# A change to a kernel

A Trainium2 kernel in Tile. Each change is traced through the code before it is run; then its result is given, and at the end why.

## The inputs

From the reference program:

~~~python
D_MODEL = 1024
BATCH = 1
SEQ = 256
DEPTH = 1
CTX_LEN = 256
GRID_W = 64
EPS = 1e-6
ML_WIDTH = D_MODEL // 2
ML_HEADS = 4
ML_HEAD_DIM = ML_WIDTH // ML_HEADS
ML_CHUNK = 128
GLA_WIDTH = D_MODEL - ML_WIDTH
GLA_HEADS = 4
GLA_DV = GLA_WIDTH // GLA_HEADS
GLA_KEY_WIDTH = GLA_WIDTH // 2
GLA_DK = GLA_KEY_WIDTH // GLA_HEADS
GLA_RANK = 16
GLA_TAU = 16.0
GLA_CHUNK = 64
CONV_W = 3
MIX_WIDTH = ML_WIDTH + GLA_WIDTH
PROJ_WIDTHS = (ML_WIDTH, ML_WIDTH, ML_WIDTH, ML_WIDTH, 4 * ML_HEADS,
               GLA_KEY_WIDTH, GLA_KEY_WIDTH, GLA_WIDTH, GLA_WIDTH, 2 * GLA_RANK)
P_TOTAL = sum(PROJ_WIDTHS)
PEER_HEADS = 8
PEER_NKEYS = 128
PEER_EXPERTS = PEER_NKEYS * PEER_NKEYS
PEER_TOPK = 16
PEER_QDIM = 256
PEER_BLOCK = 128
DEPTH_2 = 2
HEAD_DIM = 64
ROPE_THETA = 10000.0
ATTN_SCALE = HEAD_DIM ** -0.5
Q_BLOCK = 128
ATT_WIDTH = D_MODEL // 2
ATT_HEADS = ATT_WIDTH // HEAD_DIM
ATT_KV_HEADS = ATT_HEADS // 4
ATT_GROUP = ATT_HEADS // ATT_KV_HEADS
NA_WIDTH = D_MODEL // 4
def setup_inputs(seed=0):
    out = dict(first_inputs(seed))
    for name, value in second_inputs(seed + 1).items():
        if name != "x":
            out[name + "_2"] = value
    return out
def setup_inputs(seed=0):
    import zlib
    import numpy as np
    out = dict(_drawn_inputs(seed))
    spreads = {}
    factors = {'norm1_g': 7.104,
     'ml_norm_g': 28.588,
     'gla_alpha_b': 6.839,
     'gla_norm_g': 8.0,
     'norm2_g': 6.04,
     'norm_f_g': 2.727,
     'ctx_2': 3.488,
     'norm_gain_2': 8.0,
     'b_mod_2': 4.913,
     'att_q_gain_2': 8.0,
     'att_k_gain_2': 8.0,
     'pool_scale_2': 8.0,
     'na_q_gain_2': 8.0,
     'na_k_gain_2': 8.0,
     'na_rpb_2': 26.56}
    for name, (base, spread) in spreads.items():
        noise = np.random.default_rng([zlib.crc32(name.encode()), seed]).standard_normal(out[name].shape)
        drawn = base * np.exp(spread * noise) if base else spread * noise
        out[name] = jnp.asarray(drawn.astype(out[name].dtype))
    for name, factor in factors.items():
        out[name] = (out[name] * factor).astype(out[name].dtype)
    return out
~~~

## The kernel

This version passes the check below. Parts that the changes do not touch are left out, as marked.

~~~python
from contextlib import ExitStack
import numpy as np
import concourse.bass as bass
import concourse.tile as tile
from concourse import mybir
F32 = mybir.dt.float32
F32R = mybir.dt.float32r
I32 = mybir.dt.int32
U32 = mybir.dt.uint32
AF = mybir.ActivationFunctionType
ALU = mybir.AluOpType
AX = mybir.AxisListType
PSUM = bass.MemoryType.PSUM
EPS = 1e-6
P = 128
T = 256
D = 1024
# ... lines 18 to 31 left out
class Builder:
    def __init__(self, tc, A, out, dbg=None, stop=None):
        self.tc, self.nc, self.A, self.out = tc, tc.nc, A, out
# ... lines 35 to 38 left out
    def load(self, pool, shape, name, src=None, eng=None, dtype=F32, **kw):
        t = pool.tile(shape, dtype, name=name, **kw)
        (eng or self.nc.scalar).dma_start(t, self.A[name] if src is None else src)
        return t
    def rsqrt(self, pool, v, n, scale, eps, tag, mul=None):
        nc = self.nc
        x = pool.tile([P, n], F32, name=f"rsx_{tag}", tag=f"rsx_{tag}")
        y = pool.tile([P, n], F32, name=f"rsy_{tag}", tag=f"rsy_{tag}")
        t = pool.tile([P, n], F32, name=f"rst_{tag}", tag=f"rst_{tag}")
        nc.vector.tensor_scalar(x, v, scale, eps, op0=ALU.mult, op1=ALU.add)
        nc.vector.tensor_scalar(y.bitcast(I32), x.bitcast(I32), 1, None, op0=ALU.logical_shift_right)
        nc.vector.tensor_scalar(y.bitcast(I32), y.bitcast(I32), -1.0, float(0x5F3759DF),
                                op0=ALU.mult, op1=ALU.add)
        nc.vector.tensor_scalar(x, x, -0.5, None, op0=ALU.mult)
        for _ in range(3):
            nc.vector.tensor_mul(t, y, y)
            nc.vector.tensor_mul(t, t, x)
            nc.vector.scalar_tensor_tensor(y, t, 1.5, y, op0=ALU.add, op1=ALU.mult)
        if mul is not None:
            nc.vector.tensor_scalar(y, y, mul, None, op0=ALU.mult)
        return y
    def piece(self, src, split=True, low=None):
        nc = self.nc
        raw = self.st.tile([P, 1024], F32, name="raw", tag="raw", bufs=4)
        nc.sync.dma_start(raw, src)
        if not split:
            return raw
        H = self.st.tile([P, 1024], F32R, name="wH", tag="wH", bufs=self.nsplit)
        L = self.st.tile([P, 1024], F32R, name="wL", tag="wL", bufs=self.nsplit)
        nc.scalar.copy(H, raw)
        (low or nc.vector).tensor_sub(L, raw, H.bitcast(F32))
        for g, n in self.side:
            for _ in range(n):
# ... lines 72 to 78 stand in the diff
        gens = [g for g, _ in self.side]
        self.side = []
        while gens:
            for g in list(gens):
                try:
                    next(g)
                except StopIteration:
                    gens.remove(g)
    def mm3(self, ps, a, b, start, stop):
        mm = self.nc.tensor.matmul
        mm(ps, a[0], b[1], start=start, stop=False)
        mm(ps, a[0], b[0], start=False, stop=False)
        mm(ps, a[1], b[0], start=False, stop=stop)
    def acc(self, shape=(P, 512), name="acc"):
        return self.pp.tile(list(shape), F32, name=name, tag="acc", bufs=4)
    def ps(self, shape=(P, 512), name="ps"):
        return self.pp.tile(list(shape), F32, name=name, tag="ps", bufs=4)
    def proj_tok(self, src, h, cols, n=512):
        kk = 1024 // n
        out = [self.acc((P, n)) for _ in cols]
        np_ = 8 // kk
        for j in range(np_):
            H, L = self.piece(src[j])
            for o, c in zip(out, cols):
                for k in range(kk):
                    kg = j * kk + k
                    self.mm3(o, (h[0][:, kg, c:c + P], h[1][:, kg, c:c + P]),
                             (H[:, k * n:(k + 1) * n], L[:, k * n:(k + 1) * n]),
                             kg == 0, kg == 7)
        return out
    def proj_T(self, src, h, spans, n=512):
        kk = 1024 // n
        out = [self.acc((P, c1 - c0)) for c0, c1 in spans]
        for j in range(8 // kk):
            H, L = self.piece(src[j])
            for b, (o, (c0, c1)) in enumerate(zip(out, spans)):
                for k in range(kk):
                    kg = j * kk + k
                    s = k * n + b * P
                    self.mm3(o, (H[:, s:s + P], L[:, s:s + P]),
                             (h[0][:, kg, c0:c1], h[1][:, kg, c0:c1]), kg == 0, kg == 7)
        return out
    def cond(self, name):
        nc = self.nc
# ... lines 123 to 130 stand in the diff
        b = self.mp.tile([1, 512], F32, name="brow", tag="brow")
        nc.scalar.dma_start(b, brow)
        for j in range(4):
            raw = self.piece(src[j], split=False)
            for kk in range(2):
                k = 2 * j + kk
                g = 32 * (k % 4)
                nc.tensor.matmul(ps[g:g + 32], cond[:, k], raw[:, kk * 512:(kk + 1) * 512],
                                 start=k < 4, stop=k >= 4, tile_position=(0, g))
            if j == 0:
# ... lines 141 to 150 stand in the diff
    def mod_cols(self, dst, m, c):
        nc = self.nc
        ps = self.ps((P, 4, 2), name="mcps")
        for b in range(4):
            nc.tensor.matmul(ps[:, b, :], m[:, b * P:(b + 1) * P], self.sel2, start=True, stop=True)
        nc.vector.tensor_copy(dst[:, 4 * c:4 * c + 4, :], ps)
    def mod_row(self, dst, m, i):
        ps = self.ps(name="mrps")
        self.nc.tensor.matmul(ps, self.sel2[:, i:i + 1].to_broadcast([P, P]), m, start=True, stop=True)
        self.nc.scalar.copy(dst, ps)
    def rms_unit(self, pool, x, tag):
        nc = self.nc
        ss = pool.tile([P, 2], F32, name="nss", tag="nss", bufs=2)
        xn = pool.tile([P, 2, D], F32, name="nxn", tag="nxn", bufs=1)
        nc.scalar.activation(xn[:, 0], x[:, 0], AF.Square, accum_out=ss[:, 0:1])
        nc.vector.scalar_tensor_tensor(xn[:, 1], x[:, 1], 1.0, x[:, 1], op0=ALU.mult, op1=ALU.mult,
                                       accum_out=ss[:, 1:2])
        r = self.rsqrt(pool, ss, 2, 1.0 / D, EPS, "n")
        nc.vector.tensor_scalar(xn[:, 0], x[:, 0], r[:, 0:1], None, op0=ALU.mult)
        nc.scalar.activation(xn[:, 1], x[:, 1], AF.Copy, scale=r[:, 1:2])
        return xn
    def flips(self, xn):
        for kp in range(4):
            ps = self.ps((P, 2, T), name="nps")
            for tb in range(2):
                for kk in range(2):
                    k = 2 * kp + kk
                    self.nc.tensor.transpose(ps[:, kk, tb * P:(tb + 1) * P], xn[:, tb, k * P:(k + 1) * P],
                                             self.ident)
            yield kp, ps
    def affine(self, pool, src, k, A, B, h, c0):
        nc = self.nc
        d0, d1 = h[0][:, k, c0:c0 + T], h[1][:, k, c0:c0 + T]
        hf = pool.tile([P, T], F32, name="nhf", tag="nhf", bufs=4)
        nc.scalar.activation(d0, src, AF.Identity, scale=A(k), bias=B(k))
        nc.vector.tensor_scalar(hf, src, A(k), B(k), op0=ALU.mult, op1=ALU.add)
        (nc.gpsimd if k % 2 else nc.vector).tensor_sub(d1, hf, d0.bitcast(F32))
    def norm_T(self, pool, x, A, B, h, c0, tag):
        for kp, ps in self.flips(self.rms_unit(pool, x, tag)):
            for kk in range(2):
                self.affine(pool, ps[:, kk], 2 * kp + kk, A, B, h, c0)
    def build(self):
        with ExitStack() as es:
# ... lines 194 to 199 left out
            self.g2 = b1.enter_context(self.tc.tile_pool(name="b1", bufs=1, side="right")).tile(
                [P, D], F32, name="g2row")
            with self.stream(2) as self.st:
                self.mixers()
            if self.stop == "mix":
                return b1.close()
            with self.stream(3) as self.st:
                self.peer()
                b1.close()
# ... lines 209 to 211 left out
    def consts(self):
        cp, nc = self.cp, self.nc
        self.ident = self.load(cp, [P, P], "ident")
        self.sel2 = self.load(cp, [P, 2], "sel2")
        self.ones2 = self.load(cp, [1, 32], "ones2")
        self.cd, self.cd2 = self.cond("cond"), self.cond("cond2")
# ... lines 218 to 241 stand in the diff
        for c in range(2):
            cols = [c0 + tb * P for _, c0, _, _ in parts for tb in range(2)]
            out = self.proj_tok(src[c], h, cols)
            i = 0
            for x, c0, g, _ in parts:
                for tb in range(2):
                    t = pool.tile([P, 512], F32, name="aot", tag="aot", bufs=2)
                    nc.vector.tensor_mul(t, out[i], g[:, c * 512:(c + 1) * 512])
# ... lines 250 to 276 stand in the diff
                                               op0=ALU.add, op1=ALU.mult)
                for k in range(4 * c, 4 * c + 4):
# ... lines 279 to 323 stand in the diff
        def conv(dst, ps, b, lat, ctx):
            w = lambda j: cw[:, b, j:j + 1]
            y = mx.tile([P, 512], F32, name="cvy", tag="cvy", bufs=2)
            n = T + (T if ctx else 0)
            nc.scalar.activation(y[:, :n], ps[:, :n], AF.Copy, scale=w(1))
            segs = [(0, T, 64)] + ([(T, 512, T)] if ctx else [])
            for s, e, l in segs:
                yv = y[:, s:e].rearrange("p (r l) -> p r l", l=l)
                pv = ps[:, s:e].rearrange("p (r l) -> p r l", l=l)
                nc.vector.scalar_tensor_tensor(yv[:, :, 1:], pv[:, :, :l - 1], w(0), yv[:, :, 1:],
# ... lines 334 to 340 stand in the diff
        o = self.proj_T(A["w_mq"], h, [L] * 4)
        for b in range(4):
            conv(self.qT[:, b], o[b], b, True, False)
        self.v1 = mx.tile([P, 4, 4, P + 1], F32, name="v1")
        nc.gpsimd.memset(self.v1[:, :, :, P:], 1.0)
        o = self.proj_tok(A["w_mv"], h, four)
# ... lines 347 to 378 stand in the diff
        ab = self.load(gp, [P, 2, 2], "alpha_b")
        gg = self.load(gp, [P, 512], "gla_g", src=A["gla_g"].to_broadcast([P, 512]))
        gm = self.load(gp, [P, 2, P], "gla_mask")
        reset = gp.tile([P, 513], F32, name="reset")
        nc.gpsimd.memset(reset, 1.0)
        nc.gpsimd.memset(reset[:, 0::64], 0.0)
        AT = [gp.tile([P, 2, 2, P], F32, name=f"gAT{hh}") for hh in range(2)]
# ... lines 386 to 401 stand in the diff
                                             initial=0.0, op0=ALU.mult, op1=ALU.add)
                yield
                c64 = lambda a, n: a.to_broadcast([P, n, 64])
                dq = gp.tile([P, T], F32, name="dq", tag="dq", bufs=2)
                nc.vector.tensor_sub(f3(dq), b3[:, 0:4], c64(b3[:, 0:4, rp:rp + 1], 4))
                de = gp.tile([P, 512], F32, name="de", tag="de", bufs=2)
                nc.vector.tensor_sub(f3(de), c64(b3[:, :, ep:ep + 1], 8), b3)
                ex = gp.tile([P, 3, T], F32, name="gex", tag="gex", bufs=2)
                nc.scalar.activation(ex[:, 0], dq, AF.Exp, scale=1.0 / 16)
                nc.scalar.activation(ex[:, 1], dq, AF.Exp, scale=-1.0 / 16)
                nc.scalar.activation(ex[:, 2], b[:, 0:T], AF.Exp, scale=1.0 / 16)
                nc.scalar.activation(de, de, AF.Exp, scale=1.0 / 16)
                Dk = gp.tile([P, 8], F32, name="gD", tag="gD", bufs=2)
                nc.scalar.activation(Dk[:, :, None], b3[:, :, ep:ep + 1], AF.Exp, scale=1.0 / 16)
                yield
                q, k = self.gqT[:, blk], self.gkT[:, blk]
                qt[d, blk] = gp.tile([P, T], F32, name=f"qt{d}{blk}")
                kt[d, blk] = gp.tile([P, T], F32, name=f"kt{d}{blk}")
                qs[d, blk] = gp.tile([P, T], F32, name=f"qs{d}{blk}")
                nc.vector.scalar_tensor_tensor(qt[d, blk], q, 0.125, ex[:, 0], op0=ALU.mult, op1=ALU.mult)
                nc.vector.tensor_mul(kt[d, blk], k[:, 0:T], ex[:, 1])
# ... lines 423 to 428 stand in the diff
                ks = gp.tile([P, 4, P], F32, name="ks", tag="ks", bufs=2)
                nc.scalar.copy(ks, tp)
                S = gp.tile([P, 4, P], F32, name=f"SS{d}{blk}")
                SS[d, blk] = S
                order = [4, 5, 6, 7, 0, 1, 2, 3] if d == 0 else [7, 6, 5, 4, 3, 2, 1, 0]
                prev = None
                for i, c in enumerate(order[:7]):
                    r0 = 64 * (c % 2)
                    sp = self.ps((P, P), name="stps")
                    for hh in range(2):
                        hd = 2 * blk + hh
                        nc.tensor.matmul(sp[64 * hh:64 * hh + 64], ks[r0:r0 + 64, c // 2, 64 * hh:64 * hh + 64],
                                         self.gv[r0:r0 + 64, c // 2, hd * P:(hd + 1) * P],
                                         start=True, stop=True, tile_position=(r0, 64 * hh))
                    nxt = order[i + 1]
                    cur = S[:, nxt] if i >= 3 else gp.tile([P, P], F32, name="Srun", tag=f"Srun{d}{blk}", bufs=2)
                    if prev is None:
                        nc.vector.tensor_copy(cur, sp)
                    else:
                        nc.vector.scalar_tensor_tensor(cur, prev, Dk[:, c:c + 1], sp, op0=ALU.mult, op1=ALU.add)
# ... lines 449 to 459 stand in the diff
                for d in range(2):
                    for blk in range(2):
                        nc.tensor.matmul(ap[:, d, blk], kt[d, blk][r0:r0 + 64, t0:t0 + P],
                                         qt[d, blk][r0:r0 + 64, t0:t0 + P], start=True, stop=True)
                for d in range(2):
                    nc.vector.copy_predicated(AT[hh][:, d],
                                              gm[:, d:d + 1, :].bitcast(U32).to_broadcast([P, 2, P]), ap[:, d])
                op = self.acc((P, 2, P), name="glo")
                for blk in range(2):
                    hd = 2 * blk + hh
                    for d in range(2):
                        nc.tensor.matmul(op[:, blk], AT[hh][:, d, blk], self.gv[:, tb, hd * P:(hd + 1) * P],
                                         start=(d == 0), stop=False, skip_group_check=True)
                    for d in range(2):
                        for c in (2 * tb, 2 * tb + 1):
                            o0 = 64 * (c % 2)
                            nc.tensor.matmul(op[o0:o0 + 64, blk], qs[d, blk][r0:r0 + 64, c * 64:(c + 1) * 64],
                                             SS[d, blk][r0:r0 + 64, c], start=False, stop=(d == 1),
# ... lines 478 to 491 stand in the diff
            nc.scalar.copy(ig[32 * d:32 * d + 4], self.xg[64 + 32 * d:68 + 32 * d])
        b = lp.tile([64, 512], F32, name="mlb")
        r = ls
        one = lp.tile([64, 1], F32, name="mlone")
        nc.gpsimd.memset(one, 1.0)
        um = lp.tile([P, 512], F32, name="um")
        def scan(dst, src, op):
            lo, hi = slice(0, 32), slice(32, 64)
            o2, o5 = (lambda q, n: one[q].to_broadcast([32, n])), 512
            nc.vector.tensor_tensor_scan(dst[lo, T:], o2(lo, T), src[lo, T:], initial=0.0,
                                         op0=ALU.mult, op1=op)
            nc.vector.tensor_tensor_scan(dst[lo, :T], o2(lo, T), src[lo, :T], initial=dst[lo, 511:512],
                                         op0=ALU.mult, op1=op)
            nc.vector.tensor_tensor_scan(dst[hi, ::-1], o2(hi, o5), src[hi, ::-1], initial=0.0,
                                         op0=ALU.mult, op1=op)
        scan(b, ls, ALU.add)
# ... lines 508 to 511 left out
        tp = self.ps((P, 4, P), name="umtp")
        for tb in range(4):
# ... lines 514 to 518 left out
        hml = lp.tile([P, 2, 4, P], F32, name="hml")
        yield
        for h in range(4):
            sT = []
            for half in range(2):
                s = self.ps((P, 2, T), name="mlsps")
                for i in range(2):
                    sb = 2 * half + i
                    nc.tensor.matmul(s[:, i], self.kT[:, h, sb * P:(sb + 1) * P], self.qT[:, h],
                                     start=True, stop=True)
                sT.append(s)
            rb = self.ps((P, 2, T), name="rbps")
            E = []
            for d in range(2):
                nc.tensor.matmul(rb[:, d], self.ident[0:64, 32 * d + h:32 * d + h + 1].to_broadcast([64, P]),
                                 r[:, 0:T], start=True, stop=True)
                e = lp.tile([P, 4, T], F32, name="mlE", tag="mlE", bufs=2)
                for sb in range(4):
                    t0, t1 = {(0, 1): (0, P), (1, 0): (P, T)}.get((sb, d), (0, T))
                    u = umT[:, sb, 32 * d + h:32 * d + h + 1]
                    if sb >= 2:
                        nc.scalar.activation(e[:, sb], rb[:, d], AF.Exp, scale=-1.0, bias=u)
                        continue
                    dg = slice(sb * P, (sb + 1) * P)
                    nc.vector.tensor_scalar(e[:, sb, dg], rb[:, d, dg], u, 0.0, op0=ALU.subtract, op1=ALU.max)
                    nc.scalar.activation(e[:, sb, dg], e[:, sb, dg], AF.Exp, scale=-1.0)
                    nc.vector.tensor_mul(e[:, sb, dg], e[:, sb, dg], mask[:, d])
# ... lines 546 to 554 stand in the diff
            for tb in range(2):
                o = self.acc((P, 2, P + 1), name="mlo")
                for d in range(2):
                    sbs = [2, 3] + ([0] if d == 0 and tb == 0 else [1] if d == 1 and tb == 1 else [0, 1])
                    for i, sb in enumerate(sbs):
                        nc.tensor.matmul(o[:, d], E[d][:, sb, tb * P:(tb + 1) * P], self.v1[:, sb, h],
                                         start=(i == 0), stop=(i == len(sbs) - 1))
                dn = lp.tile([P, 2, 1], F32, name="mldn", tag="mldn", bufs=3)
                nc.scalar.activation(dn, o[:, :, P:], AF.Abs)
                nc.vector.tensor_tensor(dn[:, :, 0], dn[:, :, 0], en[:, tb, h::32], op=ALU.max)
                nc.vector.reciprocal(dn, dn)
# ... lines 566 to 573 stand in the diff
        t_ = lambda shape, name, dt=F32, bufs=1: pool.tile(shape, dt, name=name, tag=name, bufs=bufs)
        vals, idx = t_([P, 8, 2, 16], "tkv"), t_([P, 8, 2, 16], "tki", U32)
        for r in range(16):
            v, ix, s = vals[:, r // 2, r % 2], idx[:, r // 2, r % 2], S[:, r]
            V.max(v[:, 0:8], s)
            V.max_index(ix[:, 0:8], v[:, 0:8], s)
            V.match_replace(s, v[:, 0:8], s, -3.0e38)
            yield
            V.max(v[:, 8:16], s)
            V.max_index(ix[:, 8:16], v[:, 8:16], s)
            yield
# ... lines 585 to 587 left out
        yield
        cand, ec = t_([P, 8, NC], "tkc"), t_([P, 8, NC], "tke")
        for dst, src in ((cand, vals), (ec, xf)):
# ... lines 591 to 628 left out
        V.tensor_tensor(g, g, sm.to_broadcast([P, 8, 16]), op=ALU.mult)
        yield
        ps = self.ps((P, 3, P), name="tkps")
# ... lines 632 to 634 left out
    def peer(self):
        nc, tc, A = self.nc, self.tc, self.A
        with ExitStack() as es:
            pool = lambda name, s=es, **kw: s.enter_context(
                tc.tile_pool(name=name, bufs=1, reuse_waits="tile", **kw))
            pe = pool("peer")
            self.iota = self.load(pe, [P, P], "iota", src=A["iota"].to_broadcast([P, P]))
            sel = pe.tile([P, 3, T], F32, name="sel")
            ata = pool("ATa").tile([P, 64, T], F32, name="ATa")
            eh = ExitStack()
            hp = pool("h2", eh, side="right")
            h2 = [hp.tile([P, 8, T], F32R, name=f"h2T{i}") for i in range(2)]
            with tc.tile_pool(name="np2", bufs=1, reuse_waits="tile") as npool:
                self.norm_T(npool, self.x, lambda k: self.a2[:, k:k + 1], lambda k: self.m2[:, 0, k, 0:1],
                            h2, 0, "n2")
            def u_tile(i1, at):
                H, L = self.piece(A["u"][i1], low=nc.gpsimd if i1 < 64 and i1 % 2 else None)
# ... lines 652 to 656 left out
            with tc.tile_pool(name="tk", bufs=1, reuse_waits="tile") as tk:
                S = [tk.tile([P, 16, P], F32, name=f"S{tb}") for tb in range(2)]
                with tc.tile_pool(name="qk", bufs=1, reuse_waits="tile") as qk:
# ... lines 660 to 671 left out
                gens = [self.topk(tk, tb, S[tb], sel) for tb in range(2)]
# ... lines 673 to 677 left out
                for i1 in range(64):
                    u_tile(i1, ata[:, i1])
                    for _ in range(2):
                        next(it, None)
                for _ in it:
                    pass
# ... lines 684 to 686 left out
            eh.close()
            self.dbg("sel", sel)
            with tc.tile_pool(name="oh", bufs=1, reuse_waits="tile", side="right") as op:
                self.mp = op
                neg = op.tile([P, 2, T], F32, name="nsel")
                nc.vector.tensor_scalar(neg, sel[:, 0::2], -1.0, None, op0=ALU.mult)
                def mods():
                    for l in range(2):
                        for c in range(4):
                            yield from self.mod2(l, c)
                mods = mods()
# ... lines 698 to 722 stand in the diff
                    w = (ata if i1 < 64 else atb)[:, i1 % 64]
                    WH = vp.tile([P, T], F32R, name="WH", tag="WH", bufs=3)
                    WL = vp.tile([P, T], F32R, name="WL", tag="WL", bufs=3)
                    nc.scalar.copy(WH, w)
                    nc.gpsimd.tensor_sub(WL, w, WH.bitcast(F32))
                    H, L = self.piece(A["v"][i1])
                    for tb in range(2):
                        for dh in range(2):
                            c = slice(tb * P, (tb + 1) * P)
                            d = slice(dh * 512, (dh + 1) * 512)
                            self.mm3(out[2 * tb + dh], (WH[:, c], WL[:, c]), (H[:, d], L[:, d]),
                                     i1 == 0, i1 == 127)
                for tb in range(2):
                    for dh in range(2):
                        d = slice(dh * 512, (dh + 1) * 512)
                        t = vp.tile([P, 512], F32, name="vtmp", tag="vtmp", bufs=2)
                        nc.vector.tensor_mul(t, out[2 * tb + dh], self.g2[:, d])
# ... lines 740 to 744 left out
    def block2(self):
        nc, tc, A = self.nc, self.tc, self.A
        with ExitStack() as es:
            bp = es.enter_context(tc.tile_pool(name="b2", bufs=1))
            self.mp = bp
            with tc.tile_pool(name="nf", bufs=1) as nf:
                row = self.load(nf, [P, D], "normf", src=A["normf"].to_broadcast([P, D]))
                ss = nf.tile([P, 2], F32, name="fss")
                sq = nf.tile([P, 2, D], F32, name="fsq")
# ... lines 754 to 765 left out
    def layer(self, l, bp, ng, rope):
        nc, tc, A = self.nc, self.tc, self.A
# ... lines 768 to 771 left out
        four, tbs = [0, P, 2 * P, 3 * P], list(range(nb))
# ... lines 773 to 775 left out
        with tc.tile_pool(name="lq", bufs=1) as lq:
            new = lambda name, shape, dt=F32: lq.tile(shape, dt, name=name)
            qs = new("qs", [P, 8, nt], F32R)
            kk = [new(f"k{i}", [P, 2, 512], F32R) for i in range(2)]
# ... lines 780 to 783 left out
            with tc.tile_pool(name="lh", bufs=1, side="right") as lh:
                h = [lh.tile([P, 8, 512], F32R, name=f"b2h{i}") for i in range(2)]
                with tc.tile_pool(name="ln", bufs=1, side="right") as ln:
# ... lines 787 to 789 left out
                with tc.tile_pool(name="lt", bufs=1, side="right") as lt:
                    self.project(l, lt, h, rope, nb, nt, qs, kk, nqs, nk, av, nv, bz, ag, bn)
            gates = []
            with tc.tile_pool(name="lm", bufs=1, side="right") as lm:
                self.mp = lm
                gp = bp
                for i in range(1 if last else 2):
                    gates.append(gp.tile([P, D], F32, name=f"gate{i}", tag=f"gate{i}"))
# ... lines 798 to 805 left out
            with tc.tile_pool(name="la", bufs=1, side="right") as la:
                self.attend(l, la, nt, qs, kk, nqs, nk, av, nv, bz, ag, bn, cat)
            self.dbg(f"cat{l}", cat)
        with tc.tile_pool(name="lc", bufs=1) as lc:
# ... lines 810 to 822 left out
    def project(self, l, lt, h, rope, nb, nt, qs, kk, nqs, nk, av, nv, bz, ag, bn):
        nc, A = self.nc, self.A
        W = A["w_in_2"][l]
        four, cols = [0, P, 2 * P, 3 * P], [i * P for i in range(nb)]
        gr = self.load(lt, [P, 6, 64], "gains", src=A["gains"][l:l + 1].to_broadcast([P, 6, 64]))
# ... lines 828 to 831 left out
        def rms(parts, raws):
            n = sum(p[2] for p in parts)
            ss = lt.tile([P, 32], F32, name="hss2", tag="hss2", bufs=2)
            o = 0
            for i, c0, nh, _ in parts:
                sq = lt.tile([P, 512], F32, name="hsq2", tag="hsq2", bufs=2)[:, :nh * 64]
# ... lines 838 to 858 left out
        def gain(v, nh, i):
# ... lines 860 to 916 left out
        for c, dst in ((3, ag), (4, bn)):
            for b, o in enumerate(self.proj_T(W[c], h, [(0, nt)] * 4)):
                nc.scalar.activation(dst[:, b], o, AF.Silu)
    def attend(self, l, la, nt, qs, kk, nqs, nk, av, nv, bz, ag, bn, cat):
        nc, A = self.nc, self.A
        bias = self.load(la, [P, 2, 4, T], "na_bias", src=A["na_bias"][l])
# ... lines 923 to 943 left out
        def softmax_T(q, kH, kL, n, bi, dst):
# ... lines 945 to 955 left out
            tp = self.ps((P, n // P, P), name="tps")
# ... lines 957 to 1001 left out
def _pieces(w, n=512):
    m, kk = w.shape[1] // n, 1024 // n
# ... lines 1004 to 1017 left out
    o2 = np.zeros((1, 32), f)
# ... lines 1019 to 1021 left out
    two = lambda a, b: np.ascontiguousarray(np.stack([a.reshape(D), b.reshape(D)], -1).reshape(8, P, 2).transpose(1, 0, 2))
# ... lines 1023 to 1027 left out
    wm, gb, lw = np.zeros((D, P), f), np.zeros((P, 1), f), np.zeros((P, 2, T), f)
# ... lines 1029 to 1082 left out
    row, cl = t // 64, t % 64
# ... lines 1084 to 1100 left out
def kernel(**inputs):
# ... lines 1102 to 1105 left out
    arrays, A = {}, {}
    for name, a in arrs.items():
        a = np.ascontiguousarray(a)
        arrays[f"in_{name}_dram"] = a
        A[name] = nc.dram_tensor(f"in_{name}_dram", a.shape, mybir.dt.from_np(a.dtype), kind="ExternalInput").ap()
# ... lines 1111 to 1115 left out
~~~

## The check

Each version is built for the chip and then run in the instruction-level simulator with its race detector on. The run must end, and the outputs must be finite and agree with the reference within bounds. A version can fail by a data race, a semaphore race, a deadlock, NaN or inf, wrong values, a read of memory that it has not written, or a refusal by the build. The simulator fills memory that was never written with NaN and refuses most reads of bytes that still belong to an earlier tile. Tile gives a tile its slot at its first write; tiles of one tag take their slots in the order in which the code first writes them, while other ready work may be reordered; a deadlock over slots is found when the kernel is built.

## Change 1, to the kernel above

~~~diff
--- before.py
+++ after.py
@@ -72,7 +72,7 @@
                 next(g, None)
         return H, L
     def stream(self, nsplit):
-        self.nsplit, self.side = nsplit, []
+        self.nsplit, self.side, self.nmod = nsplit, [], 1
         p = self.tc.tile_pool(name="stream", bufs=1, reuse_waits="tile")
         return p
     def finish(self):
@@ -123,8 +123,12 @@
         raw = self.load(self.cp, [P, 8, 2], name)
         c = self.cp.tile([P, 8, 32], F32, name=name + "P")
         nc.gpsimd.memset(c, 0.0)
-        nc.scalar.activation(c[:, :, 0:2], raw, AF.Silu)
+        self.silu2(c[:, :, 0:2], raw, raw)
+        nc.vector.tensor_scalar(c[:, :, 0:2], c[:, :, 0:2], 0.5, None, op0=ALU.mult)
         return c
+    def silu2(self, dst, src, x):
+        self.nc.scalar.activation(dst, src, AF.Tanh, scale=0.5)
+        self.nc.vector.scalar_tensor_tensor(dst, dst, 1.0, x, op0=ALU.add, op1=ALU.mult)
     def mod_gen(self, cond, src, brow, got):
         nc = self.nc
         ps = self.ps(name="modps")
@@ -141,10 +145,10 @@
                 nc.tensor.matmul(ps[0:32], self.ones2, b, start=False, stop=False, tile_position=(0, 0))
             if j < 3:
                 yield
-        m = self.mp.tile([P, 512], F32, name="modP", tag="modP", bufs=2)
+        m = self.mp.tile([P, 512], F32, name="modP", tag="modP", bufs=self.nmod)
         nc.vector.tensor_copy(m, ps)
+        yield
         got(m)
-        yield
     def mod_chunk(self, cond, src, brow, got):
         for _ in self.mod_gen(cond, src, brow, got):
             pass
@@ -218,24 +222,47 @@
         self.mcols = [cp.tile([P, 2, 8, 2], F32, name=f"mc{l}") for l in range(2)]
     def mixers(self):
         nc, tc, A = self.nc, self.tc, self.A
-        with tc.tile_pool(name="mixtop", bufs=1) as mt, tc.tile_pool(name="mx", bufs=1) as mx:
-            self.g1 = mt.tile([P, D], F32, name="g1row")
-            self.mp, self.mx = mt, mx
-            self.mix_core(mx)
-            with tc.tile_pool(name="mixT", bufs=1, side="right") as tp:
-                mixT = [tp.tile([P, 8, T], F32R, name=f"mixT{i}") for i in range(2)]
-                for kp in (2, 3, 0, 1):
-                    ps = self.ps((P, 2, T), name="mtps")
-                    src = (self.mo, self.gr)[kp // 2]
-                    for kk in range(2):
-                        for tb in range(2):
-                            k = (2 * kp + kk) % 4
-                            nc.tensor.transpose(ps[:, kk, tb * P:(tb + 1) * P],
-                                                src[:, tb, k * P:(k + 1) * P], self.ident)
-                    nc.scalar.copy(mixT[0][:, 2 * kp:2 * kp + 2], ps)
-                    nc.vector.tensor_sub(mixT[1][:, 2 * kp:2 * kp + 2], ps,
-                                         mixT[0][:, 2 * kp:2 * kp + 2].bitcast(F32))
-                self.add_out(tp, A["w_out"], mixT, [(self.x, 0, self.g1, 0)])
+        es = ExitStack()
+        pool = lambda name, s=es, **kw: s.enter_context(tc.tile_pool(name=name, bufs=1, reuse_waits="tile", **kw))
+        with es:
+            self.mp = pool("mixtop")
+            self.nmod = 2
+            mx = self.mx = pool("mx")
+            er = ExitStack()
+            hp = pool("hp", er, side="right")
+            h = [hp.tile([P, 8, 512], F32R, name=f"hT{i}") for i in range(2)]
+            self.front(h)
+            self.g1 = self.gr = self.mo = self.gv = self.gkT = None
+            eg = ExitStack()
+            gla = self.gla(pool("gla", eg))
+            self.side = [(self.later(), 1), (gla, 2)]
+            self.xg = None
+            self.w_in(mx, h, True)
+            for _ in gla:
+                pass
+            eg.close()
+            mo = pool("mlo")
+            self.g1 = mo.tile([P, D], F32, name="g1row")
+            em = ExitStack()
+            self.side = [self.side[0], (self.mlstm(pool("ml", em)), 2)]
+            self.w_in(mx, h, False)
+            self.finish()
+            em.close()
+            er.close()
+            tp = pool("mixT", side="right")
+            mixT = [tp.tile([P, 8, T], F32R, name=f"mixT{i}") for i in range(2)]
+            for kp in (2, 3, 0, 1):
+                ps = self.ps((P, 2, T), name="mtps")
+                src = (self.mo, self.gr)[kp // 2]
+                for kk in range(2):
+                    for tb in range(2):
+                        k = (2 * kp + kk) % 4
+                        nc.tensor.transpose(ps[:, kk, tb * P:(tb + 1) * P],
+                                            src[:, tb, k * P:(k + 1) * P], self.ident)
+                nc.scalar.copy(mixT[0][:, 2 * kp:2 * kp + 2], ps)
+                nc.vector.tensor_sub(mixT[1][:, 2 * kp:2 * kp + 2], ps,
+                                     mixT[0][:, 2 * kp:2 * kp + 2].bitcast(F32))
+            self.add_out(tp, A["w_out"], mixT, [(self.x, 0, self.g1, 0)])
             self.dbg("x1", self.x)
     def add_out(self, pool, src, h, parts):
         nc = self.nc
@@ -250,27 +277,22 @@
                     xs = x[:, tb, c * 512:(c + 1) * 512]
                     nc.vector.tensor_add(xs, xs, t)
                     i += 1
-    def mix_core(self, mx):
+    def mod(self, c, got):
+        return self.mod_gen(self.cd, self.A["w_mod"][c], self.A["b_mod"][c], got)
+    def front(self, h):
         nc, tc, A = self.nc, self.tc, self.A
-        er = ExitStack()
-        hp = er.enter_context(tc.tile_pool(name="hp", bufs=1, side="right"))
-        h = [hp.tile([P, 8, 512], F32R, name=f"hT{i}") for i in range(2)]
         m1, m2 = (self.cp.tile([P, 2, 8, 2], F32, name=f"m{i}") for i in (1, 2))
         a1 = self.cp.tile([P, 8, 2], F32, name="a1")
         self.a2, self.m2 = self.cp.tile([P, 8], F32, name="a2"), m2
-        mod = lambda c, got: self.mod_gen(self.cd, A["w_mod"][c], A["b_mod"][c], got)
         with tc.tile_pool(name="np", bufs=1, side="right") as npool:
-            ctx = self.load(npool, [P, 2, D], "ctx", eng=nc.sync)
+            ctx = self.load(npool, [P, 2, D], "ctx")
             self.consts()
             xT = npool.tile([P, 2, 8, T], F32, name="xT")
-            for i, src in enumerate((self.x, ctx)):
-                for kp, ps in self.flips(self.rms_unit(npool, src, "n1")):
+            n1g = self.load(self.cp, [P, 8], "norm1_g")
+            def unit(i):
+                for kp, ps in self.flips(self.rms_unit(npool, (self.x, ctx)[i], "n1")):
                     (nc.scalar.copy if kp % 2 else nc.vector.tensor_copy)(xT[:, i, 2 * kp:2 * kp + 2], ps)
-            n1g = self.load(self.cp, [P, 8], "norm1_g")
-            for c in range(2):
-                for v in range(2):
-                    for _ in mod(2 * v + c, lambda m: self.mod_cols(m1[:, v], m, c)):
-                        pass
+            def affine(c):
                 k = slice(4 * c, 4 * c + 4)
                 nc.vector.scalar_tensor_tensor(a1[:, k], m1[:, 1, k], 1.0,
                                                n1g[:, k, None].to_broadcast([P, 4, 2]),
@@ -279,45 +301,70 @@
                     for i in range(2):
                         self.affine(npool, xT[:, i, k], k, lambda k: a1[:, k, i:i + 1],
                                     lambda k: m1[:, 0, k, i:i + 1], h, i * T)
+            gens = [self.mod(2 * v + c, lambda m, v=v, c=c: self.mod_cols(m1[:, v], m, c))
+                    for c in range(2) for v in range(2)]
+            def go(g, n):
+                for _ in range(n):
+                    next(g, None)
+            go(gens[0], 3)
+            unit(0)
+            go(gens[0], 1)
+            go(gens[1], 2)
+            go(gens[0], 1)
+            unit(1)
+            go(gens[1], 2)
+            go(gens[2], 2)
+            go(gens[1], 1)
+            affine(0)
+            go(gens[2], 2)
+            go(gens[3], 2)
+            go(gens[2], 1)
+            go(gens[3], 3)
+            affine(1)
         self.dbg("h", h[0].bitcast(F32))
-        def later():
-            row = lambda dst, c: lambda m: self.mod_row(dst[:, c * 512:(c + 1) * 512], m, 0)
+    def later(self):
+        nc = self.nc
+        row = lambda dst, c: lambda m: self.mod_row(dst[:, c * 512:(c + 1) * 512], m, 0)
+        for v in range(2):
             for c in range(2):
-                yield from mod(4 + c, row(self.g1, c))
-            for v in range(2):
-                for c in range(2):
-                    yield from mod(6 + 2 * v + c, lambda m: self.mod_cols(m2[:, v], m, c))
-            n2g = self.load(self.cp, [P, 8], "norm2_g")
-            nc.vector.scalar_tensor_tensor(self.a2, m2[:, 1, :, 0], 1.0, n2g, op0=ALU.add, op1=ALU.mult)
-            for c in range(2):
-                yield from mod(10 + c, row(self.g2, c))
-        with tc.tile_pool(name="gla", bufs=1) as gp:
-            self.gr = None
-            self.side = [(later(), 1)]
-            self.w_in(mx, h, self.gla(gp))
-            er.close()
-            with tc.tile_pool(name="ml", bufs=1, side="right") as lp:
-                self.side.append((self.mlstm(lp), 1))
-                self.finish()
-    def w_in(self, mx, h, gla):
+                yield from self.mod(6 + 2 * v + c, lambda m: self.mod_cols(self.m2[:, v], m, c))
+        n2g = self.load(self.cp, [P, 8], "norm2_g")
+        nc.vector.scalar_tensor_tensor(self.a2, self.m2[:, 1, :, 0], 1.0, n2g, op0=ALU.add, op1=ALU.mult)
+        for c in range(2):
+            yield from self.mod(10 + c, row(self.g2, c))
+        while self.g1 is None:
+            yield
+        for c in range(2):
+            yield from self.mod(4 + c, row(self.g1, c))
+    def w_in(self, mx, h, first):
         nc, A = self.nc, self.A
         L, LC = (0, T), (0, 512)
+        four, two = [0, P, 2 * P, 3 * P], [0, P]
+        if not first:
+            o = self.proj_tok(A["w_gr"], h, two)
+            self.gr = mx.tile([P, 2, 512], F32, name="gr")
+            for i in range(2):
+                self.silu2(self.gr[:, i], o[i], o[i])
+                nc.vector.tensor_mul(self.gr[:, i], self.gr[:, i], self.glh[:, i])
+            o = self.proj_tok(A["w_mo"], h, two)
+            self.mo = mx.tile([P, 2, 512], F32, name="mo")
+            for i in range(2):
+                nc.scalar.activation(self.mo[:, i], o[i], AF.Tanh, scale=0.5)
+            return
         misc, = self.proj_T(A["w_misc"], h, [LC], n=P)
         gb = self.load(mx, [P, 1], "gate_b")
         self.xg = mx.tile([P, 512], F32, name="xg")
         nc.vector.tensor_scalar(self.xg, misc, gb, None, op0=ALU.add)
+        o = self.proj_T(A["w_gk"], h, [LC, LC, L, L])
         self.gkT = mx.tile([P, 2, 512], F32, name="gkT")
         self.gqT = mx.tile([P, 2, T], F32, name="gqT")
-        o = self.proj_T(A["w_gk"], h, [LC, LC, L, L])
         for b in range(2):
             nc.scalar.copy(self.gkT[:, b], o[b])
             nc.vector.tensor_copy(self.gqT[:, b], o[2 + b])
-        four, two = [0, P, 2 * P, 3 * P], [0, P]
+        o = self.proj_tok(A["w_gv"], h, four)
         self.gv = mx.tile([P, 4, 512], F32, name="gv")
-        o = self.proj_tok(A["w_gv"], h, four)
         for i in range(4):
             (nc.scalar.copy if i % 2 else nc.vector.tensor_copy)(self.gv[:, i], o[i])
-        self.side.append((gla, 2))
         cw = self.load(mx, [P, 8, 3], "conv_w")
         self.kT = mx.tile([P, 4, 512], F32, name="kT")
         self.qT = mx.tile([P, 4, T], F32, name="qT")
@@ -334,7 +381,7 @@
                                                op0=ALU.mult, op1=ALU.add)
                 nc.vector.scalar_tensor_tensor(yv[:, :, :l - 1], pv[:, :, 1:], w(2), yv[:, :, :l - 1],
                                                op0=ALU.mult, op1=ALU.add)
-            nc.scalar.activation(dst, y[:, :n], AF.Silu)
+            self.silu2(dst, y[:, :n], y[:, :n])
         o = self.proj_T(A["w_mk"], h, [LC] * 4)
         for b in range(4):
             conv(self.kT[:, b], o[b], 4 + b, True, True)
@@ -347,32 +394,16 @@
         for i in range(4):
             (nc.scalar.copy if i % 2 else nc.vector.tensor_copy)(
                 self.v1[:, i, :, :P], o[i].rearrange("p (h d) -> p h d", h=4))
-        o = self.proj_tok(A["w_gr"], h, two)
-        self.gr = mx.tile([P, 2, 512], F32, name="gr")
-        for i in range(2):
-            nc.scalar.activation(self.gr[:, i], o[i], AF.Silu)
-        self.mo = mx.tile([P, 2, 512], F32, name="mo")
-        o = self.proj_tok(A["w_mo"], h, two)
-        for i in range(2):
-            nc.scalar.activation(self.mo[:, i], o[i], AF.Sigmoid)
-    def log_sigmoid(self, pool, dst, x, n):
+    def head_norm(self, pool, src, gain, tag, mul, sq=("hsq", 1)):
         nc = self.nc
-        t = pool.tile([n, 512], F32, name="lst", tag="lst", bufs=2)
-        nc.scalar.activation(t, x, AF.Abs)
-        nc.scalar.activation(t, t, AF.Exp, scale=-1.0)
-        nc.scalar.activation(t, t, AF.Ln, bias=1.0)
-        nc.vector.scalar_tensor_tensor(dst, x, 0.0, t, op0=ALU.min, op1=ALU.subtract)
-    def head_norm(self, pool, src, gain, gate, tag):
-        nc = self.nc
-        sq = pool.tile([P, 4, P], F32, name="hsq", tag="hsq", bufs=1)
+        sq = pool.tile([P, 4, P], F32, name="hsq", tag=sq[0], bufs=sq[1])
         nc.scalar.activation(sq, src, AF.Square)
         ss = pool.tile([P, 4], F32, name="hss", tag="hss", bufs=2)
         nc.vector.reduce_sum(ss, sq, axis=AX.X)
-        r = self.rsqrt(pool, ss, 4, 1.0 / P, EPS, tag)
-        nc.vector.tensor_tensor(sq, src, r[:, :, None].to_broadcast([P, 4, P]), op=ALU.mult)
-        f = sq.rearrange("p h d -> p (h d)")
-        nc.gpsimd.tensor_tensor(gate, gate, gain, op=ALU.mult)
-        nc.vector.tensor_mul(gate, f, gate)
+        r = self.rsqrt(pool, ss, 4, 1.0 / P, EPS, tag, mul=mul)
+        nc.vector.tensor_tensor(src, src, r[:, :, None].to_broadcast([P, 4, P]), op=ALU.mult)
+        f = src.rearrange("p h d -> p (h d)")
+        nc.gpsimd.tensor_tensor(f, f, gain, op=ALU.mult)
     def gla(self, gp):
         nc, A = self.nc, self.A
         lrw = self.load(gp, [P, 2, T], "lr_w2")
@@ -386,16 +417,36 @@
         for hh in range(2):
             nc.gpsimd.memset(AT[hh], 0.0)
         qt, kt, qs, SS = {}, {}, {}, {}
+        todo = []
+        while self.xg is None:
+            yield
+        for d in range(2):
+            for blk in range(2):
+                ps = self.ps(name="alps")
+                nc.tensor.matmul(ps, lrw[:, d, blk * P:(blk + 1) * P], self.xg, start=True, stop=True)
+                xa = gp.tile([P, 512], F32, name="xa", tag="xa", bufs=4)
+                t = gp.tile([P, 512], F32, name="lst", tag="lst", bufs=4)
+                nc.vector.tensor_scalar(xa, ps, ab[:, d, blk:blk + 1], None, op0=ALU.add)
+                todo.append((xa, xa, t))
+                yield
+        self.mls = self.mx.tile([64, 512], F32, name="mls")
+        todo.append((self.mls, self.xg[0:64], self.mls))
+        for _, x, t in todo:
+            nc.scalar.activation(t, x, AF.Abs)
+            nc.scalar.activation(t, t, AF.Exp, scale=-1.0)
+        yield
+        for _, x, t in todo:
+            nc.scalar.activation(t, t, AF.Ln, bias=1.0)
+        for dst, x, t in todo:
+            nc.vector.scalar_tensor_tensor(dst, x, 0.0, t, op0=ALU.min, op1=ALU.subtract)
+        yield
+        while self.gkT is None:
+            yield
         for d in range(2):
             rev = (lambda a: a) if d == 0 else (lambda a: a[:, ::-1])
             rp, ep = (32, 63) if d == 0 else (31, 0)
             for blk in range(2):
-                ps = self.ps(name="alps")
-                nc.tensor.matmul(ps, lrw[:, d, blk * P:(blk + 1) * P], self.xg, start=True, stop=True)
-                xa = gp.tile([P, 512], F32, name="xa", tag="xa", bufs=2)
-                nc.vector.tensor_scalar(xa, ps, ab[:, d, blk:blk + 1], None, op0=ALU.add)
-                self.log_sigmoid(gp, xa, xa, P)
-                b = gp.tile([P, 512], F32, name="gb", tag="gb", bufs=2)
+                xa, _, b = todo[2 * d + blk]
                 f3 = lambda a: a.rearrange("p (c l) -> p c l", l=64)
                 b3 = f3(b)
                 nc.vector.tensor_tensor_scan(rev(b), rev(reset[:, d:d + 512]), rev(xa),
@@ -423,6 +474,8 @@
                 nc.vector.scalar_tensor_tensor(qs[d, blk], q, 0.125, ex[:, 2], op0=ALU.mult, op1=ALU.mult)
                 nc.vector.tensor_mul(de, k, de)
                 yield
+                while self.gv is None:
+                    yield
                 tp = self.ps((P, 4, P), name="kstp")
                 for tb in range(4):
                     nc.tensor.transpose(tp[:, tb], de[:, tb * P:(tb + 1) * P], self.ident)
@@ -449,11 +502,10 @@
                     prev = cur
                     if i % 3 == 2:
                         yield
-        while self.gr is None:
-            yield
+        self.glh = self.mx.tile([P, 2, 512], F32, name="glh")
         for tb in range(2):
             t0 = tb * P
-            o = gp.tile([P, 2, 2, P], F32, name="go", tag="go", bufs=1)
+            o = self.glh[:, tb].rearrange("p (b h d) -> p b h d", b=2, h=2)
             for hh in range(2):
                 r0 = 64 * hh
                 ap = self.ps((P, 2, 2, P), name="attps")
@@ -478,14 +530,13 @@
                                              skip_group_check=True, tile_position=(r0, o0))
                 nc.scalar.copy(o[:, :, hh], op)
                 yield
-            self.head_norm(gp, o.rearrange("p b h d -> p (b h) d"), gg, self.gr[:, tb], "gl")
+            self.head_norm(gp, o.rearrange("p b h d -> p (b h) d"), gg, "gl", 0.5, ("xa", 4))
             yield
     def mlstm(self, lp):
         nc, A = self.nc, self.A
         mg = self.load(lp, [P, 512], "ml_g", src=A["ml_g"].to_broadcast([P, 512]))
         mask = self.load(lp, [P, 2, P], "ml_mask")
-        ls = lp.tile([64, 512], F32, name="mlls")
-        self.log_sigmoid(lp, ls, self.xg[0:64], 64)
+        ls = self.mls
         ig = lp.tile([64, 512], F32, name="mlig")
         nc.gpsimd.memset(ig, 0.0)
         for d in range(2):
@@ -546,9 +597,9 @@
                     if t1 - t0 == T:
                         og = slice((1 - sb) * P, (2 - sb) * P)
                         nc.scalar.activation(e[:, sb, og], rb[:, d, og], AF.Exp, scale=-1.0, bias=u)
-                    nc.vector.scalar_tensor_tensor(e[:, sb, t0:t1], sT[0][:, sb, t0:t1], float(P) ** -0.5,
+                    nc.vector.scalar_tensor_tensor(e[:, sb, t0:t1], sT[0][:, sb, t0:t1], 0.25 * float(P) ** -0.5,
                                                    e[:, sb, t0:t1], op0=ALU.mult, op1=ALU.mult)
-                nc.vector.scalar_tensor_tensor(e[:, 2:], sT[1], float(P) ** -0.5, e[:, 2:],
+                nc.vector.scalar_tensor_tensor(e[:, 2:], sT[1], 0.25 * float(P) ** -0.5, e[:, 2:],
                                                op0=ALU.mult, op1=ALU.mult)
                 E.append(e)
                 yield
@@ -566,8 +617,13 @@
                 hd = hml[:, tb, h]
                 nc.vector.tensor_scalar(hd, o[:, 0, :P], dn[:, 0], None, op0=ALU.mult)
                 nc.vector.scalar_tensor_tensor(hd, o[:, 1, :P], dn[:, 1], hd, op0=ALU.mult, op1=ALU.add)
+        while self.mo is None:
+            yield
         for tb in range(2):
-            self.head_norm(lp, hml[:, tb], mg, self.mo[:, tb], "ml")
+            self.head_norm(lp, hml[:, tb], mg, "ml", 0.5)
+            f = hml[:, tb].rearrange("p h d -> p (h d)")
+            nc.vector.scalar_tensor_tensor(self.mo[:, tb], self.mo[:, tb], 1.0, f, op0=ALU.add, op1=ALU.mult)
+            yield
     def topk(self, pool, tb, S, sel):
         nc = self.nc
         V, X = nc.vector, AX.X
@@ -698,25 +754,27 @@
                 for tg in range(64):
                     if tg % 2:
                         next(mods, None)
-                    o1 = op.tile([P, 4, P], F32, name="oh1", tag="oh1", bufs=2)
-                    o2 = op.tile([P, 4, P], F32, name="oh2", tag="oh2", bufs=2)
                     ps = self.ps((P, 4, P), name="Gps")
                     for i in range(4):
                         t = 4 * tg + i
+                        o1 = op.tile([P, P], F32, name="oh1", tag="oh1", bufs=8)
+                        o2 = op.tile([P, P], F32, name="oh2", tag="oh2", bufs=8)
                         (nc.gpsimd if i > 1 else nc.vector).tensor_scalar(
-                            o2[:, i], self.iota, sel[:, 1, t:t + 1], None, op0=ALU.is_equal)
+                            o2, self.iota, sel[:, 1, t:t + 1], None, op0=ALU.is_equal)
                         if i % 2:
-                            nc.scalar.activation(o1[:, i], self.iota, AF.Abs, bias=neg[:, 0, t:t + 1])
-                            nc.scalar.activation(o1[:, i], o1[:, i], AF.Relu, bias=sel[:, 2, t:t + 1],
+                            nc.scalar.activation(o1, self.iota, AF.Abs, bias=neg[:, 0, t:t + 1])
+                            nc.scalar.activation(o1, o1, AF.Relu, bias=sel[:, 2, t:t + 1],
                                                  scale=neg[:, 1, t:t + 1])
                         else:
-                            nc.vector.tensor_scalar(o1[:, i], self.iota, sel[:, 0, t:t + 1], sel[:, 2, t:t + 1],
+                            nc.vector.tensor_scalar(o1, self.iota, sel[:, 0, t:t + 1], sel[:, 2, t:t + 1],
                                                     op0=ALU.is_equal, op1=ALU.mult)
-                        nc.tensor.matmul(ps[:, i], o2[:, i], o1[:, i], start=True, stop=True)
+                        nc.tensor.matmul(ps[:, i], o2, o1, start=True, stop=True)
                     for j, at in enumerate((ata, atb)):
                         v = at[:, :, 4 * tg:4 * tg + 4]
                         nc.vector.tensor_tensor(v, v, ps[:, :, 64 * j:64 * j + 64].rearrange("p t i -> p i t"),
                                                 op=ALU.mult)
+                for _ in mods:
+                    pass
             out = [self.acc(name="vacc") for _ in range(4)]
             with tc.tile_pool(name="vw", bufs=1, reuse_waits="tile", side="right") as vp:
                 for i1 in range(128):
~~~

### Trace

**Step 1. Hunks in order.**
- `stream` sets `nmod` to 1.
- `cond` uses `silu2` and a factor of 0.5.
- `mod_gen` takes `modP` with `bufs=self.nmod` and yields before `got(m)`.
- `mixers` is rebuilt. The left pools are mixtop, mx, gla, then mlo and ml. The right pools are hp, then mixT.
- `front` interleaves four mod generators with `unit` and `affine`.
- `later` writes m2, then g2, then g1.
- `w_in` is split in two, and `conv` uses `silu2`.
- `head_norm` works in place. `log_sigmoid` is gone and its work moves into `todo`.
- `gla` writes `glh` in mx.
- `mlstm` gets a factor of 0.25 and a different tail.
- The one-hots become eight `[P, P]` slots per tag, and `mods` is drained.

**Step 2. Are the scale factors consistent?** `silu2` gives (tanh(x/2)+1)·x = 2·silu(x).
- `cond` multiplies by 0.5.
- kT and qT each carry 2, so their product carries 4. All three score paths now hold `0.25 * float(P) ** -0.5`: sb 0, sb 1 and `e[:, 2:]`. The denominator column and `en` therefore keep their former scale.
- `gr` is 2·silu, and it multiplies `glh`, which is normed with `mul=0.5`.
- `mo` is (tanh+1)·f with f halved, which is the sigmoid gate.
- GLA's own q and k come from `w_gk` without a conv, so no factor is owed there.

The algebra closes.

**Step 3. Operand rules.** In `silu2(self.gr[:, i], o[i], o[i])` the vector instruction reads `dst` from SBUF and `x` from PSUM, so it has one PSUM input. The new gpsimd operands, `f` and `gain`, are both in SBUF. The PSUM page of the Trainium skill allows one PSUM tensor input on VectorE and none on GpSimd, and both conditions are met.

**Step 4. Front schedule.** Each mod generator has three yields for j<3, a fourth after the copy, and runs `got` on the fifth call.
- gens[0] gets 3+1+1 calls, so `got` is done.
- gens[1] gets 2+2+1, done before `affine(0)`. Order c, v makes gens[0] = (v0,c0) and gens[1] = (v1,c0), which is exactly what `affine(0)` reads.
- gens[2] gets 2+2+1 and gens[3] gets 2+3, both done before `affine(1)`.

The lambdas bind `v=v, c=c`. In `later` the closures are called inside the `yield from`, while v and c are current. `brow` has one slot, and its reader is the j==0 matmul, before the next generator starts. `modP` has two slots, since `self.nmod = 2` follows `stream(2)`. At most two `modps` and one or two other `ps` tiles are live among four slots, and a slot comes back from the free pool.

**Step 5. Peer mods.** If `mod2` is one mod per call, 8 mods × 4 yields = 32, and the loop makes 32 `next` calls. The last now stops before `got`, and `for _ in mods: pass` runs it while pool oh is open. The body of `mod2` is not shown.

**Step 6. None-guards in gla by hand.** w_misc has one piece, so calls 1-2 wait on `xg`.
- w_gk j0 and j1 (calls 3-6): the four xa projections.
- w_gk j2: Abs/Exp, then Ln. j3: two waits on `gkT`.
- w_gv j0: scan and exponentials. j1: qt, then a wait on `gv`, lasting to j3.

`gkT` and `gqT` are assigned and written with no piece between them, and likewise `gv`, so no early reader sees unwritten bytes. `glh` is filled by `scalar.copy(o[:, :, hh], op)` before `head_norm`, and `for _ in gla` finishes it before `w_in(mx, h, False)` reads it.

**Step 7. todo buffers.** `(xa, xa, t)` gives min(x,0) − ln(1+exp(−|x|)) into xa. The scan then writes t as `b`, whose old contents have been read. For `(mls, xg[0:64], mls)` the last instruction reads and writes mls elementwise in place. The four `xa` slots are released by the scans before `hsq` takes that tag, with equal bytes (2048).

**Step 8. Do the acc slots deadlock?** Each (d, blk) takes five yields, so from call 19, w_mk runs calls 19-26 and w_mq 27-34. At w_mv j0, call 36 writes the first `glo`, before the four w_mv outputs are written. At j1, call 37 issues the second `glo` while all four acc slots are held until w_mv ends. Does w_mv need that glo? Its later matmuls need only `raw`, `wH`, `wL` and h. The waiting gla work holds attps at most, and `later` holds one modps. The four outputs' first writes precede this glo in tag order. Ready work may pass the blocked matmul, and the v1 copies free the slots. It closes, but only by that reordering.

**Step 9. mlstm ps slots.** Two `mlsps`, one `rbps` and one `modps` make four. `mcps` or `mrps` follows the copy that ends modps. The acc tag holds two outputs plus up to two `mlo`, which fits. `later` waits on `g1`, set before the second `w_in`, and `finish` drains both generators. `mo` is assigned before the tail reads it.

**Step 10. Space at the gla peak, in bytes.**
- mx 55488: xg 2048, gkT 4096, gqT 2048, gv 8192, kT 8192, qT 4096, cvy 4096, v1 8256, gr 4096, mo 4096, mls 2048, glh 4096, small 128.
- gla about 68900: `xa` and `lst` take 16384, the same as the former xa, lst, gb, go and hsq.
- stream 32768, hp 32768, g2row 4096, x 8192, mixtop 6144.
- visible constants about 3520.

The sum is about 211870, against about 212800. Net growth is 2048 (mls 2048 and glh 4096, less g1row 4096). It fits by about 1 KB, as far as the printed lines show; lines 194 to 199 are left out. The later ml pool (about 27 KB plus g1row) is smaller than gla, so hp remaining open costs nothing there.

**Step 11. Pool lifetimes.** gla closes before mlo opens, and what outlives it (`glh`, `mls`) is in mx. hp closes after the last projection, before mixT. em closes before er, and they are on opposite sides. The one-hot tiles are written and read per i, with 8 × 512 bytes per tag as before.

**Step 12. Weighing.** No wrong scale, stale read or missing writer was found. The residual risks are the tight space total and the acc slots in step 8. The riskiest new access is the `glh` read in the second `w_in`, closed by `for _ in gla: pass`. The forecast is that it should pass.

Verdict before the run: it passes the check (chance of passing: 77 in 100).

### Result

The version passed the check.

## Why change 1 passed

A near version read memory that it had not written, or went out of bounds:

~~~text
RuntimeError: Attempt to read data for sbuf tensor mc1_114 (id: 23) accessed memory that's partially uninitialized
~~~

From that version to this one:

~~~diff
--- before.py
+++ after.py
@@ -774,4 +774,6 @@
                         nc.vector.tensor_tensor(v, v, ps[:, :, 64 * j:64 * j + 64].rearrange("p t i -> p i t"),
                                                 op=ALU.mult)
+                for _ in mods:
+                    pass
             out = [self.acc(name="vacc") for _ in range(4)]
             with tc.tile_pool(name="vw", bufs=1, reuse_waits="tile", side="right") as vp:
~~~

The near version broke at the last block-2 modulation chunk. Change 1 swaps the end of `mod_gen` to `yield` and then `got(m)`. A chunk yields three times under `if j < 3` and once after the copy, so `got` runs only on a fifth `next`, which is also the first call of the following chunk.

In `peer`, `mods` chains 2 × 4 = 8 chunks, or 32 yields. `if tg % 2: next(mods, None)` over 64 groups makes exactly 32 calls. Call 32 stops at the last yield with `m` copied but the eighth chunk's `got` not run. `for _ in mods: pass` supplies the missing resume.

The near version lacks only those two lines, and its message names `mc1_114`, the tile built as `mc{l}` for l=1, as partially uninitialized. That fits: the last chunk, l=1 and c=3, never stored its part. The body of `mod2` is left out, so which columns stay unwritten is likely rather than shown.

In the kernel before the change, `got(m)` stood before the final `yield`, so call 32 ran it and no drain was needed. The deciding rule is in the code: work after a generator's last yield needs one more resume than it has yields.

On a chip. No chip run of this version is shown, and a pass in the simulator leaves that open.

The trace in hindsight. The forecast was right. Step 5 decided it: "8 mods × 4 yields = 32", 32 calls, and a last call that "now stops before `got`". Recounted, this holds, given its stated assumption about the unshown `mod2`. Step 12 named the `glh` read as the riskiest access; the near version failed at the tail of step 5 instead. Step 10 rested partly on left-out lines and step 8 on the scheduler passing a blocked matmul. The passing build settles both doubts for this version: space sufficed and no slot deadlock arose.

To carry over. When a yield in a generator moves ahead of its final work, count the driver's `next` calls against the yields. If they are equal, the last item's work needs a drain before its result is read.
